# A change to a kernel

A Trainium2 kernel in raw Bass. Each change is traced through the code before it is run; then its result is given, and at the end why.

## The inputs

From the reference program:

~~~python
D_MODEL = 1024
BATCH = 1
SEQ = 4096
DEPTH = 1
DEC_BATCH = 8
DEC_SEQ = 16
PAST_LEN = 1024
CHUNK = 64
SSD_WIDTH = D_MODEL // 2
SSD_HEAD_DIM = 64
SSD_HEADS = SSD_WIDTH // SSD_HEAD_DIM
SSD_GROUPS = 2
SSD_HEADS_PER_GROUP = SSD_HEADS // SSD_GROUPS
SSD_STATE = 128
CONV_WIDTH = 4
CONV_DIM = SSD_WIDTH + 2 * SSD_GROUPS * SSD_STATE
GMLP_WIDTH = D_MODEL - SSD_WIDTH
GMLP_GROUPS = 8
GMLP_GROUP_DIM = GMLP_WIDTH // GMLP_GROUPS
GMLP_CHUNK = 128
IN_PROJ = SSD_WIDTH + CONV_DIM + SSD_HEADS + 2 * GMLP_WIDTH
N_EXPERT_GROUPS = 4
EXPERTS_PER_GROUP = 8
N_EXPERTS = N_EXPERT_GROUPS * EXPERTS_PER_GROUP
TOP_K_IN_GROUP = 2
D_EXPERT = 256
MOE_BLOCK = 128
EPS = 1e-6
kernel_name = "hybrid_ssd_gmlp_hmoe_stream_step"
~~~

The reference program's inputs, by name, type and shape:

~~~text
x_prompt: float32 [1, 4096, 1024]
x_sample: float32 [8, 16, 1024]
cache_conv: float32 [1, 8, 3, 1024]
state_ssm: float32 [1, 8, 8, 64, 128]
norm1_g: float32 [1, 1024]
w_in: float32 [1, 1024, 2568]
conv_w: float32 [1, 4, 1024]
conv_b: float32 [1, 1024]
dt_bias: float32 [1, 8]
a_log: float32 [1, 8]
d_skip: float32 [1, 8]
ssm_norm_g: float32 [1, 512]
ln_v_g: float32 [1, 512]
ln_v_b: float32 [1, 512]
w_spatial: float32 [1, 8, 128, 128]
b_spatial: float32 [1, 8, 128]
w_out: float32 [1, 1024, 1024]
norm2_g: float32 [1, 1024]
w_router_group: float32 [1, 1024, 4]
b_router_group: float32 [1, 4]
w_router_expert: float32 [1, 1024, 32]
b_router_expert: float32 [1, 32]
w_gate: float32 [1, 32, 1024, 256]
w_up: float32 [1, 32, 1024, 256]
w_down: float32 [1, 32, 256, 1024]
final_norm_g: float32 [1024]
~~~

## The kernel

This version passes the check below. Parts that the changes do not touch are left out, as marked.

~~~python
from contextlib import ExitStack
import concourse.bass as bass
from concourse import mybir
F32 = mybir.dt.float32
I32 = mybir.dt.int32
U32 = mybir.dt.uint32
ALU = mybir.AluOpType
ACT = mybir.ActivationFunctionType
AX = mybir.AxisListType
P = 128
D = 1024
KD = D // P
SEQ = 4096
NP = SEQ // P
NT = NP + 1
T = NT * P
SB, SL = 8, 16
# ... lines 18 to 25 left out
NG, EG = 4, 8
NE = NG * EG
DE = 256
NR = NG + NE
# ... lines 30 to 35 left out
NBLK = 2 * T // P + NE
EPS = 1e-6
ARTANH = (2.000000007681758, 0.6666632164140268, 0.40024595229739224, 0.27965157758356346, 0.28157778304302755)
BIG = 1e30
class Steps:
    def __init__(self, eng, sem, fence=lambda n, k: None):
        self.eng, self.sem, self.base, self.n, self.fence = eng, sem, 0, 0, fence
    def inc(self, ins):
        self.n += 1
        ins.then_inc(self.sem, 1)
    def wait(self):
        self.eng.wait_ge(self.sem, self.base + self.n)
        self.fence(self.base, 0)
    def link(self, ins):
        self.inc(ins)
        self.wait()
    def loop_begin(self, per_turn):
        self.before, self.per_turn = self.base + self.n, per_turn
    def loop_at(self, turn):
        self.base, self.n = turn * self.per_turn + self.before, 0
    def loop_end(self, turns):
        assert self.n == self.per_turn, (self.n, self.per_turn)
        self.base, self.n = self.before + turns * self.per_turn, 0
def after(eng, sem, n):
    if isinstance(n, int) and n <= 0:
        return
    eng.wait_ge(sem, n)
DVE_TURN, POOL_TURN = 102, 32
def build(nc, x_prompt, x_sample, cache_conv, state_ssm, norm1_g, w_in, conv_w, conv_b, dt_bias, a_log,
# ... lines 65 to 68 left out
    with ctx:
        def sb(name, shape, dt=F32):
            return ctx.enter_context(nc.sbuf_tensor(name, shape, dt))
        def ps(name, shape):
            return ctx.enter_context(nc.psum_tensor(name, shape, F32))
        def sem(name):
            return ctx.enter_context(nc.semaphore(name))
        x2_d = nc.dram_tensor("x2_rows", [T, D], F32).ap()
        h2_d = nc.dram_tensor("h2_rows", [T, D], F32).ap()
        ys_d = nc.dram_tensor("expert_rows", [NBLK * P, D], F32).ap()
        slot_d = nc.dram_tensor("slot_tokens", [NE * T, 1], I32).ap()
        ARENA = KD * INP
        arena = sb("arena", [P, ARENA])
        w_in_sb = arena[:, :].rearrange("p (k n) -> p k n", k=KD)
        w_out_sb = sb("w_out_sb", [P, KD, D])
        ident = sb("ident", [P, P])
# ... lines 85 to 88 left out
        ones = sb("ones", [P, P])
        row_s = sb("row_s", [P, SB])
        iota_g = sb("iota_g", [P, NG])
        iota_e = sb("iota_e", [P, NE])
        neg_half = sb("neg_half", [P, 2])
# ... lines 94 to 99 left out
        aneg_b = sb("aneg_b", [P, H])
        rb_b = sb("rb_b", [P, NR])
# ... lines 102 to 108 stand in the diff
        hT = [sb(f"hT{u}", [P, KD, P]) for u in range(2)]
        xbc = sb("xbc", [P, CD])
# ... lines 111 to 123 left out
        tmp = sb("tmp", [P, W])
        ycat = sb("ycat", [P, D])
# ... lines 126 to 132 stand in the diff
        e_in = sb("e_in", [P, 3 * H])
        e_out = sb("e_out", [P, 3 * H])
        bn6 = sb("bn6", [P, 6])
        mv = sb("mv", [P, 2])
        sq = sb("sq", [P, 4])
        rs = sb("rs", [P, 8])
        lgs = sb("lgs", [P, NR])
        rt = sb("rt", [P, 16])
        gex = sb("gex", [P, NG + 1])
        gexo = sb("gexo", [P, NG + 1])
        eqt = sb("eqt", [P, NE])
        em = sb("em", [P, NE])
        oh = sb("oh", [P, 3, NE])
        rk = sb("rk", [P, NE])
        carry = sb("carry", [P, NE])
# ... lines 148 to 159 stand in the diff
        SS = ps("SS", [P, 2, 512])
        YB = ps("YB", [P, 512])
        MB = ps("MB", [P, 512])
        dt_p, acs_p, tot_p = MB[:, 0:H], MB[:, H:2 * H], MB[:, 2 * H:3 * H]
# ... lines 164 to 170 stand in the diff
            dt_done dt_read lg_read cb_read rank_read dtneg_ready dtexp_ready dtrec_ready dt_ready trid_ready acs_done bcast_done
# ... lines 172 to 183 stand in the diff
        win_loaded = [sem(f"win_loaded{k}") for k in range(2)]
        const_loaded, ws_loaded, wout_loaded = sem("const_loaded"), sem("ws_loaded"), sem("wout_loaded")
        slots_zeroed, scattered = sem("slots_zeroed"), sem("scattered")
        x2_stored, h2_stored = sem("x2_stored"), sem("h2_stored")
        convp_stored, convs_stored, vs_stored, ssm_stored = (sem(n) for n in ("convp_stored", "convs_stored", "vs_stored", "ssm_stored"))
        smp_cache_loaded, smp_st_loaded, smp_ws_loaded = sem("smp_cache_loaded"), sem("smp_st_loaded"), sem("smp_ws_loaded")
        w_loaded = sem("w_loaded")
# ... lines 191 to 200 stand in the diff
        x2_tiles = x2_d.rearrange("(t p) d -> t p d", p=P)
        h2_tiles = h2_d.rearrange("(t p) d -> t p d", p=P)
        ys_tiles = ys_d.rearrange("(t p) d -> t p d", p=P)
        def at_tile(tiles, t):
            if isinstance(t, int):
                return tiles[t, :, :]
            return tiles[bass.ds(t, 1), :, :].rearrange("a p d -> (a p) d")
# ... lines 208 to 211 left out
        used = [0]
        def take(n):
            used[0] += n
            assert used[0] <= ARENA, used[0]
            return arena[:, used[0] - n:used[0]]
# ... lines 217 to 223 left out
        xT_s = take(CB * SB * (SL + CW - 1)).rearrange("p (b q l) -> p b q l", b=CB, q=SB)
        cache_sb = take(CD)
        adt_e = take(W)
        st_dec = take(4 * SB)
# ... lines 228 to 244 stand in the diff
            return ap.rearrange("p a b -> p (a b)")
        class Turn:
# ... lines 247 to 253 left out
        def over_tiles(eng, turn, steps=None, per_turn=0):
            turn(Turn(0, 0))
            turn(Turn(0, 1))
            last = NP // 2 - 2
# ... lines 258 to 268 left out
        def transpose8(pe, src, waits, done):
# ... lines 270 to 277 left out
        def project(pe, u, out, col, n, done, waits):
# ... lines 279 to 283 left out
        def pe_turn(pe, tn):
# ... lines 285 to 291 left out
            before = (lambda b: [("xT_out", 3 + b)]) if tn.first else \
# ... lines 293 to 443 left out
            nc.tensor.transpose(MB[:, 0:NROW], rows[0:NROW, :], ident[0:NROW, 0:NROW]).then_inc(s["cols_full"], 1)
# ... lines 445 to 591 left out
        V = nc.vector
# ... lines 593 to 596 left out
        def dve_turn(dve, st, tn):
# ... lines 598 to 610 left out
            for w in range(CW - 1, -1, -1):
                for c in range(CB):
                    if tn.sample:
                        src, dst = xT_s[:, c, :, w:w + SL], xc[:, c, :].rearrange("p (q l) -> p q l", q=SB)
                    else:
                        src, dst = xT[:, c, w:w + P], xc[:, c, :]
                    if w == CW - 1:
                        ins = V.tensor_scalar(dst, src, tap[:, w, c:c + 1], cols[:, R_CBIAS + c:R_CBIAS + c + 1], ALU.mult, ALU.add)
                    else:
                        ins = V.scalar_tensor_tensor(out=dst, in0=src, scalar=tap[:, w, c:c + 1], in1=dst, op0=ALU.mult, op1=ALU.add)
# ... lines 621 to 640 left out
            for g in range(G):
                ins = V.tensor_tensor(dec[:, half(g), :], dec[:, half(g), :],
# ... lines 643 to 687 left out
                V.tensor_tensor(x_res[u][:, c], x_res[u][:, c], PB[b][:, :], ALU.add).then_inc(s["x2_half"], 1)
# ... lines 689 to 750 left out
            V.tensor_tensor(carry[:, :], carry[:, :], cnt_p, ALU.add).then_inc(s["rank_read"], 1)
# ... lines 752 to 768 left out
        def dve_sample_masks(dve, st):
# ... lines 770 to 775 left out
            for g in range(G):
                ins = V.tensor_tensor(bmask[:, g, :, :],
# ... lines 778 to 789 left out
                V.tensor_tensor(o, o, SS[:, 1, :].rearrange("p (q n) -> p q n", q=4), ALU.add).then_inc(s["smp_new"], 1)
# ... lines 791 to 800 left out
            V.tensor_copy(cols[:, :], MB[:, 0:NROW]).then_inc(s["cols_out"], 1)
# ... lines 802 to 819 left out
        def fence(n, k):
            if not isinstance(n, int):
                nc.gpsimd.tensor_tensor(spare[:, k:k + 1], neg_half[:, 0:1], neg_half[:, 0:1], ALU.mult)
# ... lines 823 to 825 left out
        def pool_turn(pool, st, tn):
# ... lines 827 to 845 left out
            if isinstance(i, int) and i == NP - 1:
                pool.wait_ge(s["dt_done"], NT)
                nc.gpsimd.memset(ws_nat[:, :, :], 0.0).then_inc(s["smp_zero"], 1)
            pool.wait_ge(s["x2sq_ready"], i + 1)
            fence(i, 1)
            root(pool, st, rs[:, 1:2], sq[:, 1:2], 1.0 / D, 1).then_inc(s["x2r_ready"], 1)
        def pool_v(pool, st, t):
            pool.wait_ge(s["bn_ready"], t + 1)
            fence(t, 1)
            root(pool, st, rs[:, 4:5], mv[:, 1:2], 1.0, 1).then_inc(s["vr_ready"], 1)
# ... lines 856 to 875 left out
        def pool_scatter(pool, i):
# ... lines 877 to 880 left out
            for k in range(2):
                nc.gpsimd.indirect_dma_start(out=slot_d[:, :], out_offset=bass.IndirectOffsetOnAxis(ap=slots[:, k:k + 1], axis=0),
                                             in_=slots[:, 2:3], in_offset=None).then_inc(scattered, 16)
        def pool_phase1(pool):
            g = nc.gpsimd
            st = Steps(pool, pool_step, fence)
# ... lines 887 to 893 stand in the diff
            st.link(g.memset(slot_zero[:], 0))
            select(ident[:], ident[:], ALU.not_equal, 1.0, 0, [[-1, P]], 1)
            select(tri[:], ones[:], ALU.is_ge, 0.0, 0, [[1, P]], -1)
# ... lines 897 to 900 left out
            select(q_of, ones[:].rearrange("p (q l) -> p q l", q=SB), ALU.is_ge, 0.0, 0, [[-SL, SB], [0, SL]], 1)
            select(q_of, q_of, ALU.is_ge, 0.0, SL - 1, [[SL, SB], [0, SL]], -1)
# ... lines 903 to 913 stand in the diff
                if t == 1:
                    pool.wait_ge(s["x_scaled"], 1)
                root(pool, st, rs[:, 0:1], sq[:, 0:1], 1.0 / D, 1).then_inc(s["xr_ready"], 1)
# ... lines 917 to 920 left out
        def sp_turn(sp, tn):
            i, j, u = tn.i, tn.j, tn.u
            v = 1 - u
            if tn.next3:
                sp.wait_ge(s["xT_full"], 2 * (i + 2))
                sp.dma_start(x_in[v][:, :], input_tile(i + 3)).then_inc(x_loaded[v], 16)
            if tn.prev:
                sp.wait_ge(s["h2_ready"], i)
                sp.dma_start(at_tile(x2_tiles, i - 1), x_res[v][:, :]).then_inc(x2_stored, 16)
                sp.dma_start(at_tile(h2_tiles, i - 1), h2[:, :]).then_inc(h2_stored, 16)
            if tn.next:
                after(sp, x2_stored, 16 * i)
                sp.dma_start(x_res[v][:, :], input_tile(i + 1)).then_inc(res_loaded[v], 16)
            if isinstance(i, int) and i == NP - 1:
                sp.wait_ge(s["xbc1_out"], NP)
                sp.dma_start(conv_prompt[0, 0, :, :], xbc[P - CW + 1:, :]).then_inc(convp_stored, 16)
                sp.wait_ge(s["dt_done"], NT)
                sp.dma_start(cache_sb[0:SB * (CW - 1), :], cache_conv.rearrange("a q l c -> (a q l) c")).then_inc(smp_cache_loaded, 16)
# ... lines 939 to 943 left out
            if tn.sample:
                sp.wait_ge(s["xbc1_out"], NT)
                for k in range(CW - 1):
                    sp.dma_start(conv_sample[0, :, k, :], xbc[SL - CW + 1 + k::SL, :]).then_inc(convs_stored, 16)
                sp.wait_ge(s["v_ready"], NT)
                sp.dma_start(gmlp_v_sample.rearrange("a q l c -> (a q l) c"), gv[:, :]).then_inc(vs_stored, 16)
            if tn.end:
                sp.wait_ge(s["smp_new"], 8)
                sp.dma_start(ssm_sample.rearrange("a q (b h) d n -> (h d) (a q) b n", b=4), st_old).then_inc(ssm_stored, 16)
                sp.wait_ge(s["stateT_out"], 1)
                sp.dma_start(ssm_prompt.rearrange("a q (b h) d n -> (h d) (a q b) n", b=4),
                             tmp[:, :].rearrange("p (b n) -> p b n", b=4)).then_inc(ssm_stored, 16)
        def sp_phase1(sp):
            for u in range(2):
                sp.dma_start(x_in[u][:, :], input_tile(u)).then_inc(x_loaded[u], 16)
            def row(dst, src):
                sp.dma_start(dst, src).then_inc(const_loaded, 16)
                count[0] += 1
            count = [0]
# ... lines 963 to 983 left out
            sp.dma_start(x_res[0][:, :], input_tile(0)).then_inc(res_loaded[0], 16)
            sp.dma_start(w_out_sb[:, :, :], w_out[0, :, :].rearrange("(k p) n -> p k n", p=P)).then_inc(wout_loaded, 16)
            sp.wait_ge(s["xT_full"], 2)
            sp.dma_start(x_in[0][:, :], input_tile(2)).then_inc(x_loaded[0], 16)
            sp.wait_ge(s["consts"], 1)
            for k in range(8):
                sp.dma_start(slot_d.rearrange("(c p n) a -> c p (n a)", c=8, p=P)[k, :, :], slot_zero[:, :]).then_inc(slots_zeroed, 16)
            over_tiles(sp, lambda tn: sp_turn(sp, tn))
        TAB_OFF, TAB_SLOT, TAB_WAIT = 0, 1, 2
# ... lines 993 to 1035 stand in the diff
            pk = flat(pickk[:, :, :])
            st.link(V.tensor_copy(pickk[:, :, :], picks[:, :, 0:2]))
            st.link(V.tensor_tensor(pos_t, over_t(iota_e[:, :]), pk.rearrange("p (t a) -> p t a", a=1).broadcast_to(shape2), ALU.is_equal))
# ... lines 1039 to 1042 left out
        def sp_phase2(sp):
            def load(e, slot):
                w = SLOT[slot]
                gup = w[:, 0:KD * 2 * DE].rearrange("p (k n) -> p k n", k=KD)
                dn = w[:, KD * 2 * DE:].rearrange("p (k n) -> p k n", k=2)
                def of(x):
                    return x[0, e, :, :] if isinstance(e, int) else x[0, bass.ds(e, 1), :, :].rearrange("a k n -> (a k) n")
# ... lines 1050 to 1101 stand in the diff
            after(pe, s["hb_ready"], b - 1)
            for k in range(KD):
# ... lines 1104 to 1273 stand in the diff
            pe_phase1(pe)
            pe_phase2(pe)
# ... lines 1276 to 1294 stand in the diff
            sp_phase2(sp)
            sp_phase3(sp)
# ... lines 1297 to 1312 left out
    for i, shape in enumerate(_OUTS):
# ... lines 1314 to 1317 left out
~~~

## The check

Each version is built for the chip and then run in the instruction-level simulator with its race detector on. The run must end, and the outputs must be finite and agree with the reference within bounds. A version can fail by a data race, a semaphore race, a deadlock, NaN or inf, wrong values, a read of memory that it has not written, or a refusal by the build. The simulator fills memory that was never written with NaN and refuses most reads of bytes that still belong to an earlier tile.

## Change 1, to the kernel above

~~~diff
--- before.py
+++ after.py
@@ -102,7 +102,6 @@
         wr_sb = sb("wr_sb", [P, KD, NR])
         wsT = sb("wsT", [P, H, P])
         slot_zero = sb("slot_zero", [P, NE * T // P // 8], I32)
-        iota_b = sb("iota_b", [P, NBLK])
         cols = sb("cols", [P, NROW])
         x_in = [sb(f"x_in{u}", [P, D]) for u in range(2)]
         x_res = [sb(f"x_res{u}", [P, D]) for u in range(2)]
@@ -126,7 +125,8 @@
         tT = sb("tT", [P, KD, P])
         h2 = sb("h2", [P, D])
         rows = h2[0:NROW, 0:P]
-        iota_i = ycat[:, 0:NR + 1 + NBLK].bitcast(I32)
+        iota_i = ycat[:, 0:NR + 1].bitcast(I32)
+        slots32 = ycat[:, 0:NE].bitcast(I32)
         dt_t = sb("dt_t", [P, H])
         adt = sb("adt", [P, H])
         dtw = sb("dtw", [P, 8, H])
@@ -148,12 +148,13 @@
         slots = sb("slots", [P, 3], I32)
         spare = sb("spare", [P, 4])
         picks = sb("picks", [P, NT, 6])
-        pend_i = sb("pend_i", [P, NE], I32)
-        tab = sb("tab", [P, 3, NBLK], I32)
+        pend_i = sb("pend_i", [P, P], I32)
+        tab = sb("tab", [P, 4, P], I32)
+        misc = sb("misc", [P, 1], I32)
+        tcol = sb("tcol", [P, 5])
+        tok0 = sb("tok0", [P, 1])
         rowpos = sb("rowpos", [P, NT, 2], I32)
         idx = [sb(f"idx{u}", [P, 1], I32) for u in range(2)]
-        fidx = [sb(f"fidx{u}", [P, 2], I32) for u in range(2)]
-        wts = sb("wts", [P, 2])
         hb2 = [gv[:, 0:DE], gv[:, DE:2 * DE]]
         PB = [ps(f"PB{u}", [P, 512]) for u in range(2)]
         TB = [ps(f"TB{u}", [P, 4, P]) for u in range(2)]
@@ -164,7 +165,7 @@
         cb_p = MB[:, 32:32 + G * P]
         lg_p, rk_p, cnt_p = MB[:, 288:288 + NR], MB[:, 324:324 + NE], MB[:, 356:356 + NE]
         sd_p = MB[:, 400:400 + 4 * SB]
-        names = """started consts w_scaled eout_a cols_full cols_out ws_full ws_out states_zero
+        names = """consts w_scaled eout_a cols_full cols_out ws_full ws_out
             xsq_ready xr_ready x_scaled xT_full xT_out
             proj0 proj1 proj_gv proj_gu proj_z xbc0_out xbc1_out gv_out gu_out z_out
             xbcT_full xbcT_out halo_saved conv_done zs_ready xc_ready cb_done xb_full xb_out
@@ -172,12 +173,12 @@
             ein_ready eout_ready seg_done decay_ready dec_ready xw_ready
             mixed_done bn_ready vr_ready v_ready ycat_hi
             ydiag_done yoff_done states_done state_ready gated_ready ysq_ready yr_ready ycat_ready
-            ycT_full ycT_out out0 out1 x2_half x2_ready x2sq_ready x2r_ready h2_ready
+            ycT_full ycT_out out0 out1 x2_half x2sq_ready x2r_ready h2_ready
             h2T_full h2T_out logits_done gexin_ready gexout_ready pick_ready rank_done slots_ready
             smp_zero smp_cache_T smp_cache_out smp_ws_T smp_ws_out smp_st_T smp_st_out smp_masks smp_dec_full
             smp_dec_out smp_new stateT_full stateT_out
-            fenced tables gx_T gx_out0 gx_out1 gu_full silu_out hb_ready hbT_full hbT_out dn_full dn_out0 dn_out1
-            idx_free fin_idx fin_sq fin_r fin_out""".split()
+            tab_cols tab_rows tab_half fenced tables gx_T gx_out0 gx_out1 gu_full silu_out hb_ready hbT_full hbT_out dn_full dn_out0 dn_out1
+            fin_add fin_idx fin_sq fin_r fin_out""".split()
         s = {n: sem(n) for n in names}
         x_loaded = [sem(f"x_loaded{u}") for u in range(2)]
         res_loaded = [sem(f"res_loaded{u}") for u in range(2)]
@@ -191,10 +192,10 @@
         idx_loaded = [sem(f"idx_loaded{u}") for u in range(2)]
         gathered = [sem(f"gathered{u}") for u in range(2)]
         ys_stored = [sem(f"ys_stored{u}") for u in range(2)]
-        fx_loaded = [sem(f"fx_loaded{u}") for u in range(2)]
-        fy_gathered = [sem(f"fy_gathered{u}") for u in range(2)]
+        fx_loaded = [sem(f"fx_loaded{r}") for r in range(4)]
+        fy_gathered = [sem(f"fy_gathered{r}") for r in range(4)]
         fy_stored = [sem(f"fy_stored{u}") for u in range(2)]
-        gf_loaded, fin_w, fin_one, fin_add, pool_fin = (sem(n) for n in ("gf_loaded", "fin_w", "fin_one", "fin_add", "pool_fin"))
+        gf_loaded, fin_w, fin_one, pool_fin = (sem(n) for n in ("gf_loaded", "fin_w", "fin_one", "pool_fin"))
         dve_step, pool_step = sem("dve_step"), sem("pool_step")
         x_tiles = x_prompt.rearrange("a (t p) d -> (a t) p d", p=P)
         y_tiles = y_prompt.rearrange("a (t p) d -> (a t) p d", p=P)
@@ -228,17 +229,17 @@
         used[0] = 0
         WSLOT = KD * 2 * DE + 2 * D
         SLOT = [take(WSLOT) for _ in range(2)]
-        cmp_t = take(NBLK * NE).rearrange("p (b e) -> p b e", e=NE)
-        tab_i = take(2 * NE).bitcast(I32)
-        tab_f = take(2 * NBLK).rearrange("p (a b) -> p a b", a=2)
-        tab_b = take(NBLK).bitcast(I32)
         pickk = take(2 * NT).rearrange("p (t a) -> p t a", a=2)
         pos_t = take(2 * NT * NE).rearrange("p (t e) -> p t e", e=NE)
         used[0] = 0
-        y_row = [[take(D) for _ in range(2)] for _ in range(2)]
+        FB = 4
+        y_row = [[take(D) for _ in range(2)] for _ in range(FB)]
+        x_row = [take(D) for _ in range(FB)]
         fin_o = [take(D) for _ in range(2)]
         gf_b = take(D)
         fin_s = take(D)
+        fidx = [take(2).bitcast(I32) for _ in range(FB)]
+        wts = [take(2) for _ in range(FB)]
         def half(b):
             return slice(4 * b, 4 * b + 4)
         def flat(ap):
@@ -887,7 +888,7 @@
             def select(out, in_, op, fill, base, pattern, mult):
                 st.link(g.affine_select(out=out, in_=in_, compare_op=op, fill=fill, base=base, pattern=pattern,
                                         channel_multiplier=mult))
-            g.memset(neg_half[:], -0.5).then_inc(s["started"], 1)
+            st.inc(g.memset(neg_half[:], -0.5))
             st.inc(g.memset(ident[:], 0.0))
             st.inc(g.memset(ones[:], 1.0))
             st.inc(g.memset(row_s[:], 1.0))
@@ -903,11 +904,10 @@
             st.link(g.tensor_tensor(tri_s[:], tri[:], blk_s[:], ALU.mult))
             st.inc(g.iota(iota_i[:, 0:NG], pattern=[[1, NG]], base=-NG, channel_multiplier=0))
             st.inc(g.iota(iota_i[:, NG:NR], pattern=[[1, NE]], base=-NE, channel_multiplier=0))
-            st.inc(g.iota(iota_i[:, NR:NR + 1], pattern=[[1, 1]], base=0, channel_multiplier=1))
-            st.link(g.iota(iota_i[:, NR + 1:], pattern=[[1, NBLK]], base=0, channel_multiplier=0))
+            st.link(g.iota(iota_i[:, NR:NR + 1], pattern=[[1, 1]], base=0, channel_multiplier=1))
             st.inc(g.tensor_copy(iota_g[:], iota_i[:, 0:NG]))
             st.inc(g.tensor_copy(iota_e[:], iota_i[:, NG:NR]))
-            st.inc(g.tensor_copy(iota_b[:], iota_i[:, NR + 1:]))
+            st.inc(g.tensor_copy(tok0[:], iota_i[:, NR:NR + 1]))
             g.tensor_copy(tok_id[:], iota_i[:, NR:NR + 1]).then_inc(s["consts"], 1)
             for t in range(2):
                 pool.wait_ge(s["xsq_ready"], t + 1)
@@ -993,43 +993,69 @@
         hTb = xdt[:, 0:2 * P].rearrange("p (k t) -> p k t", k=2)
         silu_g = [ycat[:, 0:DE], ycat[:, DE:2 * DE]]
         YBv = YB[:, 0:2 * P].rearrange("p (k t) -> p k t", k=2)
-        def over_blocks(eng, turn):
-            turn(0, 0, False)
-            turn(0, 1, False)
-            last = NBLK // 2 - 1
-            with eng.Fori(1, last) as j:
-                turn(j, 0, False)
-                turn(j, 1, False)
-            turn(last, 0, False)
-            turn(last, 1, True)
+        SURE = 2 * T // P // 2
+        def entry(eng, row, at, low, high):
+            return eng.value_load(tab[0:1, row, bass.ds(at, 1)], min_val=low, max_val=high)
+        def pairs_used(eng):
+            return eng.value_load(misc[0:1, 0:1], min_val=SURE, max_val=NBLK // 2)
+        def over_pairs(eng, pair):
+            used = pairs_used(eng)
+            pair(0)
+            with eng.Fori(1, SURE) as j:
+                pair(j)
+            with eng.Fori(SURE, NBLK // 2) as j:
+                with eng.If(j < used):
+                    pair(j)
+            return used
         def dve_tables(dve, st):
-            cnt, nb, pend, pstart = eqt[:, :], em[:, :], oh[:, 0, :], oh[:, 1, :]
-            st.link(V.tensor_scalar(tab_i[:, 0:NE], carry[:, :], float(P - 1), None, ALU.add))
-            st.link(V.tensor_scalar(tab_i[:, NE:2 * NE], tab_i[:, 0:NE], 7, None, ALU.logical_shift_right))
-            st.link(V.tensor_copy(nb, tab_i[:, NE:2 * NE]))
+            nb, some, pend, pstart, nth = (eqt[:, :], em[:, :], oh[:, 0, :], oh[:, 1, :], oh[:, 2, :])
+            ni = slots32[:, 0:NE]
+            col = [rt[:, c:c + 1] for c in range(12)]
+            block, ebase, kth, start, place, last = col[0:6]
+            st.link(V.tensor_scalar(ni, carry[:, :], float(P - 1), None, ALU.add))
+            st.link(V.tensor_scalar(ni, ni, 7, None, ALU.logical_shift_right))
+            st.link(V.tensor_copy(nb, ni))
+            st.inc(V.tensor_scalar(some, nb, 1.0, None, ALU.min))
             st.link(V.tensor_tensor_scan(out=pend, data0=ones[:, 0:NE], data1=nb, initial=0.0, op0=ALU.mult, op1=ALU.add))
+            st.link(V.memset(some[:, 0:1], 1.0))
             st.inc(V.tensor_tensor(pstart, pend, nb, ALU.subtract))
-            st.link(V.tensor_scalar(pend_i[:, :], pend, 1.0, None, ALU.add))
-            shape = [P, NBLK, NE]
-            def over_b(x):
-                return x.rearrange("p (a e) -> p a e", a=1).broadcast_to(shape)
-            def over_e(x):
-                return x.rearrange("p (b a) -> p b a", a=1).broadcast_to(shape)
-            st.link(V.tensor_tensor(cmp_t, over_b(pend), over_e(iota_b[:, :]), ALU.is_le))
-            st.link(V.tensor_reduce(tab_f[:, 0, :], cmp_t, AX.X, ALU.add))
-            st.link(V.tensor_scalar(tab_f[:, 0, :], tab_f[:, 0, :], float(NE - 1), float(-NE), ALU.min, ALU.add))
-            st.link(V.tensor_tensor(cmp_t, over_b(iota_e[:, :]), over_e(tab_f[:, 0, :]), ALU.is_equal))
-            st.link(V.tensor_tensor(cmp_t, cmp_t, over_b(pstart), ALU.mult))
-            st.link(V.tensor_reduce(tab_f[:, 1, :], cmp_t, AX.X, ALU.add))
-            st.link(V.tensor_tensor(tab_f[:, 1, :], iota_b[:, :], tab_f[:, 1, :], ALU.subtract))
-            st.link(V.tensor_scalar(tab_f[:, 1, :], tab_f[:, 1, :], float(T // P - 1), float(P), ALU.min, ALU.mult))
-            st.link(V.scalar_tensor_tensor(out=tab_f[:, 1, :], in0=tab_f[:, 0, :], scalar=float(T), in1=tab_f[:, 1, :],
-                                           op0=ALU.mult, op1=ALU.add))
-            st.inc(V.tensor_scalar(tab[:, TAB_OFF, :], tab_f[:, 1, :], float(NE * T), None, ALU.add))
-            st.inc(V.tensor_scalar(tab[:, TAB_WAIT, :], tab_f[:, 0, :], float(NE + 1), 48.0, ALU.add, ALU.mult))
-            st.link(V.tensor_scalar(tab_b[:, :], tab_f[:, 0, :], float(NE), None, ALU.add))
-            st.link(V.tensor_scalar(tab_b[:, :], tab_b[:, :], 1, None, ALU.bitwise_and))
-            V.tensor_scalar(tab[:, TAB_SLOT, :], tab_b[:, :], float(WSLOT), None, ALU.mult).then_inc(s["tables"], 1)
+            st.link(V.tensor_tensor_scan(out=nth, data0=ones[:, 0:NE], data1=some, initial=0.0, op0=ALU.mult, op1=ALU.add))
+            cmp = rk[:, :]
+            st.link(V.tensor_scalar(cmp, pend, tok0[:, :], None, ALU.is_le))
+            st.inc(V.tensor_reduce(ebase, cmp, AX.X, ALU.add))
+            st.link(V.tensor_tensor(cmp, cmp, some, ALU.mult))
+            st.inc(V.tensor_reduce(kth, cmp, AX.X, ALU.add))
+            st.link(V.tensor_scalar(last, nth[:, NE - 1:NE], -1.0, None, ALU.add))
+            st.inc(V.tensor_tensor(kth, kth, last, ALU.min))
+            st.link(V.tensor_scalar(ebase, ebase, float(NE - 1), float(-NE), ALU.min, ALU.add))
+            st.link(V.tensor_scalar(cmp, iota_e[:, :], ebase, None, ALU.is_equal))
+            st.link(V.tensor_tensor(cmp, cmp, pstart, ALU.mult))
+            st.link(V.tensor_reduce(start, cmp, AX.X, ALU.add))
+            st.link(V.tensor_tensor(place, tok0[:, :], start, ALU.subtract))
+            st.link(V.tensor_scalar(place, place, float(T // P - 1), float(P), ALU.min, ALU.mult))
+            st.inc(V.scalar_tensor_tensor(out=place, in0=ebase, scalar=float(T), in1=place, op0=ALU.mult, op1=ALU.add))
+            st.link(V.tensor_copy(ni[:, 0:1], kth))
+            st.link(V.tensor_scalar(ni[:, 0:1], ni[:, 0:1], 1, None, ALU.bitwise_and))
+            st.inc(V.tensor_scalar(tcol[:, 0:1], place, float(NE * T), None, ALU.add))
+            st.inc(V.tensor_scalar(tcol[:, 1:2], ni[:, 0:1], float(WSLOT), None, ALU.mult))
+            st.inc(V.tensor_scalar(tcol[:, 2:3], kth, 1.0, 48.0, ALU.add, ALU.mult))
+            st.link(V.tensor_scalar(cmp, nth, tok0[:, :], None, ALU.is_le))
+            st.link(V.tensor_reduce(start, cmp, AX.X, ALU.add))
+            st.link(V.tensor_scalar(tcol[:, 3:4], start, float(NE - 1), None, ALU.min))
+            st.inc(V.tensor_scalar(last, tok0[:, :], 1.0, None, ALU.add))
+            st.wait()
+            st.link(V.tensor_scalar(cmp, nth, last, None, ALU.is_le))
+            st.link(V.tensor_tensor(cmp, cmp, pend, ALU.mult))
+            st.link(V.tensor_reduce(start, cmp, AX.X, ALU.max))
+            V.tensor_scalar(tcol[:, 4:5], start, 1.0, None, ALU.add).then_inc(s["tab_cols"], 1)
+            st.link(V.tensor_scalar(misc[:, :], pend[:, NE - 1:NE], 1.0, None, ALU.add))
+            st.link(V.tensor_scalar(misc[:, :], misc[:, :], 1, None, ALU.logical_shift_right))
+            dve.wait_ge(s["tab_rows"], 1)
+            V.tensor_copy(tab[0:1, :, :], MB[0:1, :].rearrange("p (a b) -> p a b", a=4)).then_inc(s["tab_half"], 1)
+            dve.wait_ge(s["tab_rows"], 2)
+            V.tensor_copy(pend_i[0:1, :], MB[0:1, 0:P]).then_inc(s["tables"], 1)
+        def dve_rows_of_picks(dve, st):
+            pstart = oh[:, 1, :]
             shape2 = [P, 2 * NT, NE]
             def over_t(x):
                 return x.rearrange("p (a e) -> p a e", a=1).broadcast_to(shape2)
@@ -1050,52 +1076,51 @@
                 sp.dma_start(gup[:, :, 0:DE], of(w_gate).rearrange("(k p) n -> p k n", p=P)).then_inc(w_loaded, 16)
                 sp.dma_start(gup[:, :, DE:], of(w_up).rearrange("(k p) n -> p k n", p=P)).then_inc(w_loaded, 16)
                 sp.dma_start(dn, of(w_down).rearrange("(k p) n -> p k n", p=P)).then_inc(w_loaded, 16)
+            def load_kth(k, slot):
+                load(entry(sp, 3, k, 0, NE - 1), slot)
             sp.wait_ge(ssm_stored, 32)
             sp.wait_ge(s["smp_new"], 8)
             load(0, 0)
+            sp.wait_ge(s["tables"], 1)
             sp.wait_ge(w_loaded, 48)
-            load(1, 1)
-            sp.wait_ge(s["tables"], 1)
+            load_kth(1, 1)
             with sp.Fori(1, NE // 2) as m:
                 for c in range(2):
-                    e = 2 * m + c
-                    before = sp.value_load(pend_i[0:1, bass.ds(e - 2, 1)], min_val=1, max_val=NBLK + 1)
-                    sp.wait_ge(w_loaded, 48 * e)
+                    k = 2 * m + c
+                    expert = entry(sp, 3, k, 0, NE - 1)
+                    before = sp.value_load(pend_i[0:1, bass.ds(k - 2, 1)], min_val=1, max_val=NBLK + 1)
+                    sp.wait_ge(w_loaded, 48 * k)
                     sp.wait_ge(s["dn_full"], before)
-                    load(e, c)
+                    load(expert, c)
         def pool_phase2(pool):
+            pool.wait_ge(s["tables"], 1)
             pool.wait_ge(scattered, 32 * NT)
             pool.wait_ge(h2_stored, 16 * NT)
-            pool.wait_ge(s["tables"], 1)
-            def numbers(b, u, j):
-                off = pool.value_load(tab[0:1, TAB_OFF, bass.ds(b, 1)], min_val=0, max_val=(NE - 1) * T + T - P)
-                pool.dma_start(idx[u][:, :], slot_d[bass.ds(off, P), :]).then_inc(idx_loaded[u], 16)
-            def turn(j, u, last):
-                b = 2 * j + u
-                if not last:
-                    numbers(b + 1, 1 - u, j)
-                pool.wait_ge(idx_loaded[u], 16 * (j + 1))
-                after(pool, s["gx_T"], 2 * (b - 1))
-                after(pool, s["fenced"], b)
-                nc.gpsimd.tensor_tensor(spare[:, 1:2], neg_half[:, 0:1], neg_half[:, 0:1], ALU.mult).then_inc(s["fenced"], 1)
-                nc.gpsimd.indirect_dma_start(out=x_in[u][:, :], out_offset=None, in_=h2_d[:, :],
-                                             in_offset=bass.IndirectOffsetOnAxis(ap=idx[u][:, 0:1], axis=0)).then_inc(gathered[u], 16)
-                pool.wait_ge(gathered[u], 16 * (j + 1))
-            numbers(0, 0, 0)
-            over_blocks(pool, turn)
-        def pe_rows(pe, u, j):
-            b = 2 * j + u
+            def gather(p):
+                offs = [entry(pool, TAB_OFF, 2 * p + u, 0, NE * T - P) for u in range(2)]
+                for u in range(2):
+                    after(pool, gathered[u], 16 * p)
+                    pool.dma_start(idx[u][:, :], slot_d[bass.ds(offs[u], P), :]).then_inc(idx_loaded[u], 16)
+                for u in range(2):
+                    b = 2 * p + u
+                    pool.wait_ge(idx_loaded[u], 16 * (p + 1))
+                    after(pool, s["gx_T"], 2 * (b - 1))
+                    after(pool, s["fenced"], b)
+                    nc.gpsimd.tensor_tensor(spare[:, 1:2], neg_half[:, 0:1], neg_half[:, 0:1], ALU.mult).then_inc(s["fenced"], 1)
+                    nc.gpsimd.indirect_dma_start(out=x_in[u][:, :], out_offset=None, in_=h2_d[:, :],
+                                                 in_offset=bass.IndirectOffsetOnAxis(ap=idx[u][:, 0:1], axis=0)).then_inc(gathered[u], 16)
+            gather(0)
+            return over_pairs(pool, lambda j: gather(j + 1))
+        def pe_rows(pe, b, u, j):
             pe.wait_ge(gathered[u], 16 * (j + 1))
             for k in range(2):
                 after(pe, s[f"gx_out{k}"], b)
                 for c in range(4):
-                    x = x_in[u][:, (4 * k + c) * P:(4 * k + c + 1) * P]
-                    mm = nc.tensor.transpose(TB[k][:, c, :], x, ident[:])
+                    mm = nc.tensor.transpose(TB[k][:, c, :], x_in[u][:, (4 * k + c) * P:(4 * k + c + 1) * P], ident[:])
                 mm.then_inc(s["gx_T"], 1)
-        def pe_gate_up(pe, u, j):
-            b = 2 * j + u
-            slot = pe.value_load(tab[0:1, TAB_SLOT, bass.ds(b, 1)], min_val=0, max_val=WSLOT)
-            ready = pe.value_load(tab[0:1, TAB_WAIT, bass.ds(b, 1)], min_val=48, max_val=48 * NE)
+        def pe_gate_up(pe, b, u):
+            slot = entry(pe, TAB_SLOT, b, 0, WSLOT)
+            ready = entry(pe, TAB_WAIT, b, 48, 48 * NE)
             pe.wait_ge(w_loaded, ready)
             for k in range(2):
                 pe.wait_ge(s[f"gx_out{k}"], b + 1)
@@ -1104,170 +1129,216 @@
                 mm = nc.tensor.matmul(PB[u][:, :], hT[u][:, k, :], arena[:, bass.ds(slot + k * 2 * DE, 2 * DE)],
                                       start=k == 0, stop=k == KD - 1)
             mm.then_inc(s["gu_full"], 1)
+        def pe_table_rows(pe):
+            pe.wait_ge(s["tab_cols"], 1)
+            pe.wait_ge(s["rank_read"], NT)
+            for c in range(4):
+                mm = nc.tensor.transpose(MB[0:1, c * P:(c + 1) * P], tcol[:, c:c + 1], ident[:])
+            mm.then_inc(s["tab_rows"], 1)
+            pe.wait_ge(s["tab_half"], 1)
+            nc.tensor.transpose(MB[0:1, 0:P], tcol[:, 4:5], ident[:]).then_inc(s["tab_rows"], 1)
         def pe_phase2(pe):
+            pe_table_rows(pe)
+            pe.wait_ge(s["stateT_out"], 1)
             pe.wait_ge(s["tables"], 1)
-            pe.wait_ge(s["stateT_out"], 1)
             pe.wait_ge(s["h2T_out"], 2 * NT)
             pe.wait_ge(s["h2_ready"], NT)
-            pe.wait_ge(s["smp_new"], 8)
-            def turn(j, u, last):
-                b = 2 * j + u
-                nj, nu = (j, 1) if u == 0 else (j + 1, 0)
-                if not last:
-                    pe_rows(pe, nu, nj)
-                    pe_gate_up(pe, nu, nj)
-                pe.wait_ge(s["hb_ready"], b + 1)
-                after(pe, s["hbT_out"], b)
-                for k in range(2):
-                    mm = nc.tensor.transpose(YBv[:, k, :], hb2[u][:, k * P:(k + 1) * P], ident[:])
-                mm.then_inc(s["hbT_full"], 1)
-                slot = pe.value_load(tab[0:1, TAB_SLOT, bass.ds(b, 1)], min_val=0, max_val=WSLOT)
-                pe.wait_ge(s["hbT_out"], b + 1)
-                for n in range(2):
-                    after(pe, s[f"dn_out{n}"], b)
+            def pair(j):
+                for u in range(2):
+                    b = 2 * j + u
+                    nj, nu = (j, 1) if u == 0 else (j + 1, 0)
+                    pe_gate_up(pe, 2 * nj + nu, nu)
+                    pe.wait_ge(s["hb_ready"], b + 1)
+                    after(pe, s["hbT_out"], b)
                     for k in range(2):
-                        mm = nc.tensor.matmul(SS[:, n, :], hTb[:, k, :],
-                                              arena[:, bass.ds(slot + KD * 2 * DE + k * D + n * 512, 512)],
-                                              start=k == 0, stop=k == 1)
-                mm.then_inc(s["dn_full"], 1)
-            pe_rows(pe, 0, 0)
+                        mm = nc.tensor.transpose(YBv[:, k, :], hb2[u][:, k * P:(k + 1) * P], ident[:])
+                    mm.then_inc(s["hbT_full"], 1)
+                    pe_rows(pe, b + 2, u, j + 1)
+                    slot = entry(pe, TAB_SLOT, b, 0, WSLOT)
+                    pe.wait_ge(s["hbT_out"], b + 1)
+                    for n in range(2):
+                        after(pe, s[f"dn_out{n}"], b)
+                        for k in range(2):
+                            mm = nc.tensor.matmul(SS[:, n, :], hTb[:, k, :],
+                                                  arena[:, bass.ds(slot + KD * 2 * DE + k * D + n * 512, 512)],
+                                                  start=k == 0, stop=k == 1)
+                    mm.then_inc(s["dn_full"], 1)
+            pe_rows(pe, 0, 0, 0)
+            pe_rows(pe, 1, 1, 0)
             pe_gate_up(pe, 0, 0)
-            over_blocks(pe, turn)
+            over_pairs(pe, pair)
         def act_phase2(act):
             act.wait_ge(x2_stored, 16 * NT)
+            act.wait_ge(s["tables"], 1)
             def rows0(b, u):
                 act.wait_ge(s["gx_T"], 2 * b + 1)
                 after(act, s["gu_full"], b - 1)
                 nc.scalar.activation(hT[u][:, half(0), :], TB[0][:, :, :], ACT.Copy).then_inc(s["gx_out0"], 1)
-            def turn(j, u, last):
-                b = 2 * j + u
-                if not last:
-                    rows0(b + 1, 1 - u)
+            def silu(b, u):
                 act.wait_ge(s["gu_full"], b + 1)
                 after(act, s["hb_ready"], b - 1)
                 nc.scalar.activation(silu_g[u], PB[u][:, 0:DE], ACT.Silu).then_inc(s["silu_out"], 1)
-                act.wait_ge(s["hbT_full"], b + 1)
-                after(act, s["dn_full"], b + 1)
-                nc.scalar.activation(hTb, YBv, ACT.Copy).then_inc(s["hbT_out"], 1)
-                act.wait_ge(s["dn_full"], b + 2)
-                after(act, ys_stored[u], 16 * j)
-                nc.scalar.activation(x_res[u][:, 0:512], SS[:, 0, :], ACT.Copy).then_inc(s["dn_out0"], 1)
-                act.wait_ge(s["dn_out1"], b + 1)
-                act.wait_ge(s["dn_out0"], b + 1)
-                act.dma_start(at_tile(ys_tiles, b), x_res[u][:, :]).then_inc(ys_stored[u], 16)
+            def pair(j):
+                for u in range(2):
+                    b = 2 * j + u
+                    act.wait_ge(s["hbT_full"], b + 1)
+                    after(act, s["dn_full"], b + 1)
+                    nc.scalar.activation(hTb, YBv, ACT.Copy).then_inc(s["hbT_out"], 1)
+                    silu(b + 1, 1 - u)
+                    rows0(b + 2, u)
+                    act.wait_ge(s["dn_full"], b + 2)
+                    after(act, ys_stored[u], 16 * j)
+                    nc.scalar.activation(x_res[u][:, 0:512], SS[:, 0, :], ACT.Copy).then_inc(s["dn_out0"], 1)
+                    act.wait_ge(s["dn_out1"], b + 1)
+                    act.wait_ge(s["dn_out0"], b + 1)
+                    act.dma_start(at_tile(ys_tiles, b), x_res[u][:, :]).then_inc(ys_stored[u], 16)
             rows0(0, 0)
-            over_blocks(act, turn)
+            rows0(1, 1)
+            silu(0, 0)
+            return over_pairs(act, pair)
         def dve_phase2(dve):
             def rows1(b, u):
                 dve.wait_ge(s["gx_T"], 2 * b + 2)
                 after(dve, s["gu_full"], b - 1)
                 V.tensor_copy(hT[u][:, half(1), :], TB[1][:, :, :]).then_inc(s["gx_out1"], 1)
-            def turn(j, u, last):
-                b = 2 * j + u
-                if not last:
-                    rows1(b + 1, 1 - u)
+            def gate(b, u):
                 dve.wait_ge(s["silu_out"], b + 1)
                 after(dve, s["hbT_full"], b - 1)
                 V.tensor_tensor(hb2[u], silu_g[u], PB[u][:, DE:], ALU.mult).then_inc(s["hb_ready"], 1)
-                dve.wait_ge(s["dn_full"], b + 2)
-                after(dve, ys_stored[u], 16 * j)
-                V.tensor_copy(x_res[u][:, 512:], SS[:, 1, :]).then_inc(s["dn_out1"], 1)
+            def pair(j):
+                for u in range(2):
+                    b = 2 * j + u
+                    gate(b + 1, 1 - u)
+                    rows1(b + 2, u)
+                    dve.wait_ge(s["dn_full"], b + 2)
+                    after(dve, ys_stored[u], 16 * j)
+                    V.tensor_copy(x_res[u][:, 512:], SS[:, 1, :]).then_inc(s["dn_out1"], 1)
             dve.wait_ge(x2_stored, 16 * NT)
+            dve.wait_ge(s["tables"], 1)
             rows1(0, 0)
-            over_blocks(dve, turn)
+            rows1(1, 1)
+            gate(0, 0)
+            return over_pairs(dve, pair)
+        LAST = NP // FB
         def over_out(eng, turn):
-            turn(0, 0)
-            turn(0, 1)
-            with eng.Fori(1, NP // 2) as j:
-                turn(j, 0)
-                turn(j, 1)
-            turn(NP // 2, 0)
+            for r in range(FB):
+                turn(0, r)
+            with eng.Fori(1, LAST) as q:
+                for r in range(FB):
+                    turn(q, r)
+            turn(LAST, 0)
+        def ahead(q, r, n):
+            q, r = q + (r + n) // FB, (r + n) % FB
+            if isinstance(q, int) and FB * q + r > NP:
+                return None
+            return q, r
+        def whole(eng, used):
+            eng.wait_ge(s["gx_T"], 4 * used + 4)
+            eng.wait_ge(s["dn_full"], 2 * used + 1)
         def sp_phase3(sp):
-            sp.wait_ge(s["dn_full"], NBLK + 1)
+            whole(sp, pairs_used(sp))
+            sp.wait_ge(w_loaded, 48 * NE)
             sp.dma_start(gf_b, final_norm_g.rearrange("(a n) -> a n", a=1).broadcast_to([P, D])).then_inc(gf_loaded, 16)
-            for u in range(2):
-                sp.wait_ge(s["gx_T"], 2 * NBLK)
-                sp.dma_start(x_in[u][:, :], x2_tiles[u, :, :]).then_inc(fx_loaded[u], 16)
-            def turn(j, u):
-                t = 2 * j + u
+            def load(q, r):
+                sp.dma_start(x_row[r], at_tile(x2_tiles, FB * q + r)).then_inc(fx_loaded[r], 16)
+            for r in range(FB):
+                load(0, r)
+            def turn(q, r):
+                t = FB * q + r
                 sp.wait_ge(s["fin_out"], t + 1)
                 known = isinstance(t, int)
                 out = y_sample.rearrange("b l d -> (b l) d") if known and t == NP else at_tile(y_tiles, t)
-                sp.dma_start(out, fin_o[u]).then_inc(fy_stored[u], 16)
-                if not known or t + 2 <= NP:
-                    sp.dma_start(x_in[u][:, :], at_tile(x2_tiles, t + 2)).then_inc(fx_loaded[u], 16)
-            turn(0, 0)
-            turn(0, 1)
-            with sp.Fori(1, NP // 2 - 1) as j:
-                turn(j, 0)
-                turn(j, 1)
-            for t in range(NP - 2, NT):
-                turn(t // 2, t % 2)
+                sp.dma_start(out, fin_o[r % 2]).then_inc(fy_stored[r % 2], 16)
+                if not isinstance(q, int) or ahead(q, r, FB):
+                    load(q + 1, r)
+            for r in range(FB):
+                turn(0, r)
+            with sp.Fori(1, LAST - 1) as q:
+                for r in range(FB):
+                    turn(q, r)
+            for t in range(NP - FB, NT):
+                turn(t // FB, t % FB)
             for u in range(2):
                 sp.wait_ge(fy_stored[u], 16 * (NP // 2 + 1 - u))
             for sm, n in ((convp_stored, 1), (convs_stored, CW - 1), (vs_stored, 1), (ssm_stored, 2), (x2_stored, NT), (h2_stored, NT)):
                 sp.wait_ge(sm, 16 * n)
-        def pool_phase3(pool, st):
+        def pool_phase3(pool, used):
+            whole(pool, used)
             for u in range(2):
-                pool.wait_ge(ys_stored[u], 16 * (NBLK // 2))
-            def turn(j, u):
-                t = 2 * j + u
+                pool.wait_ge(gathered[u], 16 * used + 16)
+                pool.wait_ge(ys_stored[u], 16 * used)
+            def gather(q, r):
+                t = FB * q + r
                 pool.wait_ge(s["fin_idx"], t + 1)
-                after(pool, s["fin_out"], t - 1)
+                after(pool, s["fin_add"], t - FB + 1)
                 fence(t, 2)
                 for k in range(2):
-                    nc.gpsimd.indirect_dma_start(out=y_row[u][k], out_offset=None, in_=ys_d[:, :],
-                                                 in_offset=bass.IndirectOffsetOnAxis(ap=fidx[u][:, k:k + 1], axis=0)).then_inc(fy_gathered[u], 16)
-                if isinstance(t, int) and t == 0:
-                    return
-                pool_r(t - 1)
-            def pool_r(t):
+                    nc.gpsimd.indirect_dma_start(out=y_row[r][k], out_offset=None, in_=ys_d[:, :],
+                                                 in_offset=bass.IndirectOffsetOnAxis(ap=fidx[r][:, k:k + 1], axis=0)).then_inc(fy_gathered[r], 16)
+            def turn(q, r):
+                t = FB * q + r
+                nxt = ahead(q, r, FB - 1)
+                if nxt:
+                    gather(*nxt)
+                o = r % 2
                 pool.wait_ge(s["fin_sq"], t + 1)
                 fence(t, 1)
-                nc.gpsimd.tensor_scalar(rs[:, 0:1], sq[:, 0:1], 1.0 / D, EPS, ALU.mult, ALU.add).then_inc(pool_fin, 1)
+                nc.gpsimd.tensor_scalar(rs[:, o:o + 1], sq[:, o:o + 1], 1.0 / D, EPS, ALU.mult, ALU.add).then_inc(pool_fin, 1)
                 pool.wait_ge(pool_fin, t + 1)
-                nc.gpsimd.tensor_tensor(rs[:, 0:1], rs[:, 0:1], neg_half[:, 0:1], ALU.pow).then_inc(s["fin_r"], 1)
+                nc.gpsimd.tensor_tensor(rs[:, o:o + 1], rs[:, o:o + 1], neg_half[:, 0:1], ALU.pow).then_inc(s["fin_r"], 1)
+            for r in range(FB - 1):
+                gather(0, r)
             over_out(pool, turn)
-            pool_r(NP)
-        def act_phase3(act):
-            def turn(j, u):
-                t = 2 * j + u
-                act.wait_ge(fin_add, t + 1)
-                nc.scalar.activation(fin_s, x_in[u][:, :], ACT.Square, accum_out=sq[:, 0:1]).then_inc(s["fin_sq"], 1)
+        def act_phase3(act, used):
+            def turn(q, r):
+                t = FB * q + r
+                act.wait_ge(s["fin_add"], t + 1)
+                after(act, s["fin_r"], t - 1)
+                nc.scalar.activation(fin_s, x_row[r], ACT.Square, accum_out=sq[:, r % 2:r % 2 + 1]).then_inc(s["fin_sq"], 1)
                 act.wait_ge(s["fin_sq"], t + 1)
             over_out(act, turn)
-        def dve_phase3(dve):
-            def turn(j, u):
-                t = 2 * j + u
+        def dve_phase3(dve, used):
+            def prepare(q, r):
+                t = FB * q + r
                 known = isinstance(t, int)
-                dve.wait_ge(fx_loaded[u], 16 * (j + 1))
-                dve.wait_ge(fy_gathered[u], 32 * (j + 1))
-                if not known or t + 2 <= NP:
-                    src = rowpos[:, t + 2, :] if known else rowpos[:, bass.ds(t + 2, 1), :].rearrange("p a c -> p (a c)")
-                    V.tensor_copy(fidx[u][:, :], src).then_inc(s["fin_idx"], 1)
+                src = rowpos[:, t, :] if known else rowpos[:, bass.ds(t, 1), :].rearrange("p a c -> p (a c)")
+                V.tensor_copy(fidx[r], src).then_inc(s["fin_idx"], 1)
                 w = picks[:, t, 4:6] if known else picks[:, bass.ds(t, 1), 4:6].rearrange("p a c -> p (a c)")
-                after(dve, s["fin_out"], t)
-                V.tensor_copy(wts[:, :], w).then_inc(fin_w, 1)
+                V.tensor_copy(wts[r], w).then_inc(fin_w, 1)
+            def turn(q, r):
+                t = FB * q + r
                 dve.wait_ge(fin_w, t + 1)
-                V.scalar_tensor_tensor(out=x_in[u][:, :], in0=y_row[u][0], scalar=wts[:, 0:1], in1=x_in[u][:, :],
+                dve.wait_ge(fx_loaded[r], 16 * (q + 1))
+                dve.wait_ge(fy_gathered[r], 32 * (q + 1))
+                V.scalar_tensor_tensor(out=x_row[r], in0=y_row[r][0], scalar=wts[r][:, 0:1], in1=x_row[r],
                                        op0=ALU.mult, op1=ALU.add).then_inc(fin_one, 1)
+                if not (isinstance(t, int) and t == 0):
+                    scale(*ahead(q - 1, r, FB - 1))
                 dve.wait_ge(fin_one, t + 1)
-                V.scalar_tensor_tensor(out=x_in[u][:, :], in0=y_row[u][1], scalar=wts[:, 1:2], in1=x_in[u][:, :],
-                                       op0=ALU.mult, op1=ALU.add).then_inc(fin_add, 1)
+                V.scalar_tensor_tensor(out=x_row[r], in0=y_row[r][1], scalar=wts[r][:, 1:2], in1=x_row[r],
+                                       op0=ALU.mult, op1=ALU.add).then_inc(s["fin_add"], 1)
+                dve.wait_ge(s["fin_add"], t + 1)
+                if not isinstance(q, int) or ahead(q, r, FB):
+                    prepare(q + 1, r)
+            def scale(q, r):
+                t = FB * q + r
+                o = r % 2
                 dve.wait_ge(s["fin_r"], t + 1)
-                after(dve, fy_stored[u], 16 * j)
-                V.scalar_tensor_tensor(out=fin_o[u], in0=x_in[u][:, :], scalar=rs[:, 0:1], in1=gf_b,
+                count = 2 * q + r // 2
+                after(dve, fy_stored[o], 16 * count)
+                V.scalar_tensor_tensor(out=fin_o[o], in0=x_row[r], scalar=rs[:, o:o + 1], in1=gf_b,
                                        op0=ALU.mult, op1=ALU.mult).then_inc(s["fin_out"], 1)
             dve.wait_ge(gf_loaded, 16)
-            for u in range(2):
-                V.tensor_copy(fidx[u][:, :], rowpos[:, u, :]).then_inc(s["fin_idx"], 1)
-            turn(0, 0)
-            turn(0, 1)
-            with dve.Fori(1, NP // 2 - 1) as j:
-                turn(j, 0)
-                turn(j, 1)
-            for t in range(NP - 2, NT):
-                turn(t // 2, t % 2)
+            for r in range(FB):
+                prepare(0, r)
+            for r in range(FB):
+                turn(0, r)
+            with dve.Fori(1, LAST - 1) as q:
+                for r in range(FB):
+                    turn(q, r)
+            for t in range(NP - FB, NT):
+                turn(t // FB, t % FB)
+            scale(LAST, 0)
         block = ctx.enter_context(nc.Block())
         @block.tensor
         def _(pe):
@@ -1276,19 +1347,17 @@
         @block.scalar
         def _(act):
             act_phase1(act)
-            act_phase2(act)
-            act_phase3(act)
+            act_phase3(act, act_phase2(act))
         @block.vector
         def _(dve):
             st = dve_phase1(dve)
             dve_tables(dve, st)
-            dve_phase2(dve)
-            dve_phase3(dve)
+            dve_rows_of_picks(dve, st)
+            dve_phase3(dve, dve_phase2(dve))
         @block.gpsimd
         def _(pool):
             st = pool_phase1(pool)
-            pool_phase2(pool)
-            pool_phase3(pool, st)
+            pool_phase3(pool, pool_phase2(pool))
         @block.sync
         def _(sp):
             sp_phase1(sp)
~~~

### Trace

1. Hunks in order.
- `iota_b` goes; `iota_i` shrinks; `slots32` is a view of `ycat`.
- `pend_i` becomes [P, P] and `tab` [P, 4, P]; `misc`, `tcol`, `tok0` are new; `fidx`, `wts` leave the fixed tiles.
- Semaphores: `started`, `states_zero`, `x2_ready`, `idx_free` go; `tab_cols`, `tab_rows`, `tab_half` come; `fin_add` moves into `s`; `fx_loaded`, `fy_gathered` grow to 4.
- Arena: table scratch goes; phase 3 holds four `y_row` pairs, four `x_row`, `fidx`, `wts`.
- Pool phase 1 fills `tok0`.
- The tables are computed with blocks on partitions, then transposed by PE through `MB`.
- Weight loads follow the k-th non-empty expert; phase 2 runs a data-dependent count of pairs.
- Phase 3 becomes a ring of FB = 4 tiles.

2. Arena sums. WSLOT = 8*512 + 2048 = 6144, two slots 12288, plus `pickk` 66 and `pos_t` 66*32 = 2112 gives 14466. Phase 3: 8192 + 4096 + 2048 + 1024 + 1024 = 16384, plus 8 + 8 = 16400. ARENA = 8*2568 = 20544. Both fit. The fixed tiles grow by roughly 900 bytes; their total cannot be formed from the printed lines.

3. Table columns. `tcol` 0 to 2 are counted by `st.inc` and waited by the next link; column 3 is linked; column 4 carries `tab_cols`. PE waits `tab_cols` 1 and `rank_read` NT before writing `MB`. DVE copies four rows after `tab_rows` 1 and increments `tab_half`; PE waits for it before overwriting `MB`; DVE then waits `tab_rows` 2. A [P,1] input with a [P,P] identity gives [1,P]. Four transposes in one bank accumulate nothing, which the Trainium skill's PSUM page describes as harmless. `tables` comes last, after `tab`, `misc` and `pend_i`.

4. Table values. 2T/P = 66 blocks at least, so SURE = 33; NBLK = 98, so at most 49 pairs. `tab` is read to index 2*49+1 = 99, below 128. The k = 0 entry of row 3 counts `nth <= 0` as none, giving expert 0, which matches `load(0, 0)`. The offset tops out at 31T + 32*128 = NE*T - P, inside the declared bound.

5. Is `cmp` overwritten by the multiply while the `ebase` reduce still reads it? Both are on VectorE with no wait between them. The queue is strict FIFO and the skill's vector page describes a pipeline flush between ops; its measured hazard is the read-after-write. Low suspicion.

6. PE no longer waits `smp_new` 8. Those increments come from DVE phase 1, ahead of `tables` on the same FIFO engine, and PE waits `tables` before touching `SS`. The removed wait is covered by that line.

7. Phase 2 first trip. PE issues rows 0, rows 1 (needs `gx_out` 1), gate_up 0. ACT gives rows0 for 0 and 1, then silu 0; DVE mirrors it with gate 0. In pair 0, u=0: gate_up 1 needs `gx_out` 2, present; the hb transpose needs `hb_ready` 1, present; rows 2 needs gather(1), issued in Pool's pair 0 after `gx_T` 2. ACT copies `hTb` before silu 1 and rows0(2), and the down matmul waits `hbT_out` 1. No cycle. At the end rows 0 to 2*used+1 give `gx_T` = 4*used+4, and `dn_full` reaches 2*used+1; both equal the thresholds in `whole`.

8. Weight slots beyond the K non-empty experts. If the block total is odd and K is at most 30, load K+1 waits only for `dn_full` = total+1 and writes the slot that the padding block still reads. That is a possible race, dependent on the routing. With all 32 experts used no such load exists. The router data is not printed, so this stays conditional.

9. Does a Pool gather reach `y_row` while a weight load is still writing? `gather` waits `fin_idx`, whose first increment follows `dve.wait_ge(gf_loaded, 16)`, and SP issues that DMA after `sp.wait_ge(w_loaded, 48 * NE)`. Closed.

10. Phase 3 on Pool, first trips. The prologue gathers tiles 0, 1, 2. Turn t calls `ahead(q, r, FB - 1)` and gathers t+3. For t = 0 this needs `fin_idx` 4, given by the four prologue `prepare` calls. `after(pool, s["fin_add"], t - FB + 1)` guards the reuse of the row. Middle trip t = 12: gather 15 needs `fin_idx` 16; DVE turn 11 prepared tile 15. DVE turn 13 scales tile 12, needing `fin_r` 13 from Pool turn 12. This runs.

11. Last trips on Pool. LAST = 32 // 4 = 8, and `over_out` runs `eng.Fori(1, LAST)`, so q = 1..7 (the end is exclusive, as `turn(LAST, 0)` supplies tile 32). For q = 7 the tiles are 28, 29, 30, 31 and the look-ahead tiles 31, 32, 33, 34. The guard in `ahead` is `isinstance(q, int) and FB * q + r > NP`. Inside the loop q is a loop register value, so the guard is skipped and a pair is always returned. At q = 7, r = 2, Pool therefore executes gather(8, 1), tile 33, and waits `fin_idx` >= 34.

12. How many `fin_idx` increments does DVE make? The prologue gives tiles 0 to 3. `turn(0, r)` prepares 4 to 7. `dve.Fori(1, LAST - 1)` covers tiles 4 to 27 and prepares 8 to 31. The tail has integer q: tile 28 prepares 32; tiles 29 to 32 find `ahead` returning None. The total is 33. No other printed line increments it.

13. Consequence: Pool stops at tile 30 before its `fin_sq` wait, so `fin_r` stays at 30. DVE in turn 31 calls scale for tile 30 and waits `fin_r` 31. SP then waits `fin_out` 31 for ever. DVE's loop ends one trip early and peels the tail with integers; Pool's does not. No data value alters this count.

14. ACT uses `over_out` without look-ahead, so its loop range is right; it too stalls, at tile 32, because DVE never issues `fin_add` 33. `fin_o` reuse waits `fy_stored` at 2q + r//2 stores, which matches two tiles of each parity per ring turn.

15. Weighing: the weight-slot race of step 8 needs empty experts and an odd total. The Pool wait for `fin_idx` 34 against 33 increments is met on every schedule and every input. The forecast is a hang in the last quarter of the output phase.

Verdict before the run: it deadlocks (chance of passing: 3 in 100).

### Result

The version deadlocked.

~~~text
DeadlockException: Deadlock detected!
simulate(): machine quiescent with 5 timeline(s) still parked — deadlock:
  The program has branches, so an instruction said to be still to come may never run.
  Core 0: PL is stuck at I-7138 (RegisterAlu, just before kernel.py:823): fin_idx (Sem208) is 33 and must be >= 34. Everything found on this core that adds to it has run; DVE I-6090 (TensorCopy, kernel.py:1305) is the last in program order.
  Core 0: SP is stuck at I-7580 (DMACopy, kernel.py:1251): fin_out (Sem211) is 30 and must be >= 31. DVE I-6118 (TensorScalarPtr, kernel.py:1329) would add 1, but comes 1 instruction after I-6117, where DVE is stuck; 2 more instructions would add to it.
  Core 0: ACT is stuck at I-3664 (EventSemaphore, just before kernel.py:1297): fin_add (Sem207) is 31 and must be >= 32. DVE I-6120 (TensorScalarPtr, kernel.py:1318) would add 1, but comes 2 instructions after I-6117, where DVE is stuck; 1 more instruction would add to it.
  Core 0: DVE is stuck at I-6117 (EventSemaphore, just before kernel.py:1329): fin_r (Sem210) is 30 and must be >= 31. PL I-7109 (TensorTensor, kernel.py:1288) adds 1 on each pass of its loop, and PL is stuck in that loop at I-7138; 4 more instructions would add to it.
  Core 0: PE is stuck at I-7601 (EventSemaphore): barrier_Pool_Activation_PE_DVE_SP_release (Sem97) is 0 and must be >= 1. PL I-7608 (EventSemaphore) would add 4, but comes 27 instructions after I-7138, where PL is stuck.
~~~

## Trying a fix

Steps 11 to 13 found it: PL waits `fin_idx` >= 34 for tile 33, against 33 DVE increments. A repair can give `ahead` integers on Pool's last ring turn. Peeling it in `over_out` matches the loops of DVE and SP; an extra `fin_idx` would feed a tile that does not exist.

~~~diff
--- before.py
+++ after.py
@@ -1224,8 +1224,9 @@
             for r in range(FB):
                 turn(0, r)
-            with eng.Fori(1, LAST) as q:
+            with eng.Fori(1, LAST - 1) as q:
                 for r in range(FB):
                     turn(q, r)
-            turn(LAST, 0)
+            for t in range(NP - FB, NT):
+                turn(t // FB, t % FB)
         def ahead(q, r, n):
             q, r = q + (r + n) // FB, (r + n) % FB
~~~

The loop covers tiles 4 to 27 and gathers up to 30. The integer tail gathers 31 at tile 28 and 32 at tile 29, then nothing, so `fin_idx` 33 suffices. ACT makes the same 33 turns. In the tail `fence` emits nothing, as in the integer prologue. The remaining risk is a fault near tiles 31 and 32, which the hang hid; the counts of `fin_r`, `fin_out` and `fy_stored` agree there. Chance of passing: 90 in 100.

The patched version passed the check.

The run confirms that Pool's last trips end within 33 `fin_idx` increments and that no second fault shows on these inputs; it was not run on a chip. The patch cures the fault. It keeps the ring of FB = 4 and its look-ahead, and only unrolls four more turns on Pool and ACT. Step 8's weight loads beyond the non-empty experts remain a place to mend, since other routing may reach them.

## Why change 1 failed

A bound test that works only on Python integers is absent inside a runtime loop, so without a run-time guard such as `eng.If` every trip there must be one whose look-ahead exists. That rule comes from the code's own guard and counts. Before the change, Pool's turn gathered only its own tile, at most 32, and the prefetching DVE had its own integer tail. The Trainium skill's page on debugging hangs names unsatisfiable semaphore waits as a cause, so a chip would hang too.

The trace in hindsight. Steps 11 and 12 decided it, and step 13's stopping points for Pool, DVE and SP hold as well.

Step 14 is false where it has ACT stall "at tile 32, because DVE never issues `fin_add` 33". DVE parks in turn 31 before that turn's `fin_add`, so the count is 31 and ACT waits for 32, at tile 31.

Step 8's weight-slot race stays unsettled for inputs that leave experts empty. Its arithmetic holds: with K non-empty experts the padding block reads the slot of expert K-1, and load K+1 writes that same slot. The patched version still has these lines, and its pass shows only that this check reported no race there on these inputs. A guard that skips loads beyond the K experts would close it only if the waits on `w_loaded` stop counting the skipped loads: as printed, `sp.wait_ge(w_loaded, 48 * k)` and `sp.wait_ge(w_loaded, 48 * NE)` would then never be met.

To carry over. When a turn with look-ahead runs inside a runtime loop and its bound test works only on Python integers, run the loop's last trip by hand and compare the highest index it waits for with the total increments the producer gives.
